# Reordered start-up (first input block, first weights, first projection group) and a shortened final-norm tail

A Trainium2 kernel in Tile, reviewed for correctness before it was run.

## The reference

~~~python
import math
import jax, jax.numpy as jnp
from jax import lax
import numpy as np
D_MODEL = 1024
BATCH = 1
SEQ = 512
DEPTH = 1
DEC_BATCH = 1
DEC_SEQ = 1024
PAST_LEN = 128
MIX_WIDTH = D_MODEL
ATT_WIDTH = MIX_WIDTH // 2
LRU_WIDTH = MIX_WIDTH - ATT_WIDTH
N_ATT_HEADS = 4
HEAD_DV = ATT_WIDTH // N_ATT_HEADS
HEAD_DK = HEAD_DV // 2
QK_WIDTH = N_ATT_HEADS * 2 * HEAD_DK
N_LRU_BLOCKS = 8
LRU_BLOCK = LRU_WIDTH // N_LRU_BLOCKS
CONV_W = 4
CONV_PAD_L = 2
RG_C = 8.0
D_FF = ((8 * D_MODEL // 3 + 255) // 256) * 256
IN_WIDTH = 2 * QK_WIDTH + ATT_WIDTH + 2 * LRU_WIDTH
Q_BLOCK = 128
NORM_EPS = 1e-6
kernel_name = "hymba_diffattn_rglru_encoder"
def rmsnorm(x, g):
    xf = x.astype(jnp.float32)
    y = xf * lax.rsqrt(jnp.mean(xf * xf, axis=-1, keepdims=True) + NORM_EPS)
    return (y * g.astype(jnp.float32)).astype(x.dtype)
def alibi_slopes(n):
    return jnp.asarray([2.0 ** (-8.0 * (h + 1) / n) for h in range(n)], dtype=jnp.float32)
def diff_attention(q, k, v, lam):
    B, S = q.shape[0], q.shape[1]
    nb = S // Q_BLOCK
    scale = 1.0 / math.sqrt(HEAD_DK)
    slopes = alibi_slopes(N_ATT_HEADS)
    qb = q.reshape(B, nb, Q_BLOCK, N_ATT_HEADS, 2, HEAD_DK).transpose(1, 0, 2, 3, 4, 5)
    starts = jnp.arange(nb, dtype=jnp.int32) * Q_BLOCK
    kpos = jnp.arange(S, dtype=jnp.int32)
    def block(args):
        qblk, start = args
        s = jnp.einsum('bqhmd,bkhmd->bhmqk', qblk, k,
                       preferred_element_type=jnp.float32) * scale
        qpos = start + jnp.arange(Q_BLOCK, dtype=jnp.int32)
        dist = jnp.abs(qpos[:, None] - kpos[None, :]).astype(jnp.float32)
        s = s - slopes[None, :, None, None, None] * dist[None, None, None]
        p = jax.nn.softmax(s, axis=-1)
        w = p[:, :, 0] - lam * p[:, :, 1]
        return jnp.einsum('bhqk,bkhd->bqhd', w.astype(v.dtype), v)
    o = lax.map(block, (qb, starts))
    return o.transpose(1, 0, 2, 3, 4).reshape(B, S, N_ATT_HEADS, HEAD_DV)
def centred_dwconv(x, w, b):
    S = x.shape[1]
    xp = jnp.pad(x, ((0, 0), (CONV_PAD_L, CONV_W - 1 - CONV_PAD_L), (0, 0)))
    out = xp[:, 0:S] * w[0]
    for j in range(1, CONV_W):
        out = out + xp[:, j:j + S] * w[j]
    return out + b
def _lin_combine(left, right):
    a1, b1 = left
    a2, b2 = right
    return a1 * a2, a2 * b1 + b2
def rg_lru(x, w_r, b_r, w_i, b_i, lam, reverse):
    B, S, W = x.shape
    xf = x.astype(jnp.float32)
    xb = xf.reshape(B, S, N_LRU_BLOCKS, LRU_BLOCK)
    r = jax.nn.sigmoid(jnp.einsum('bsnc,ncd->bsnd', xb, w_r.astype(jnp.float32)).reshape(B, S, W)
                       + b_r.astype(jnp.float32))
    i = jax.nn.sigmoid(jnp.einsum('bsnc,ncd->bsnd', xb, w_i.astype(jnp.float32)).reshape(B, S, W)
                       + b_i.astype(jnp.float32))
    log_a = -RG_C * r * jax.nn.softplus(-lam.astype(jnp.float32))
    a = jnp.exp(log_a)
    mult = jnp.sqrt(jnp.maximum(-jnp.expm1(2.0 * log_a), 1e-12))
    bterm = mult * (i * xf)
    _, h = lax.associative_scan(_lin_combine, (a, bterm), axis=1, reverse=reverse)
    return h
def encoder_layer(x, layer, norm_mix, w_in, conv_w, conv_b, w_rg, b_rg, w_ig, b_ig,
                  lru_lambda, lambda_q1, lambda_k1, lambda_q2, lambda_k2, subln_g,
                  w_out, norm_ffn, w_gate, w_up, w_down):
    B, S, _ = x.shape
    lam_init = 0.8 - 0.6 * math.exp(-0.3 * layer)
    h = rmsnorm(x, norm_mix)
    proj = h @ w_in
    q, k, v, xr, gate = jnp.split(
        proj, [QK_WIDTH, 2 * QK_WIDTH, 2 * QK_WIDTH + ATT_WIDTH,
               2 * QK_WIDTH + ATT_WIDTH + LRU_WIDTH], axis=-1)
    q = q.reshape(B, S, N_ATT_HEADS, 2, HEAD_DK)
    k = k.reshape(B, S, N_ATT_HEADS, 2, HEAD_DK)
    v = v.reshape(B, S, N_ATT_HEADS, HEAD_DV)
    f32 = jnp.float32
    lam = (jnp.exp(jnp.sum(lambda_q1.astype(f32) * lambda_k1.astype(f32)))
           - jnp.exp(jnp.sum(lambda_q2.astype(f32) * lambda_k2.astype(f32))) + lam_init)
    o = diff_attention(q, k, v, lam)
    o = rmsnorm(o, subln_g) * (1.0 - lam_init)
    o = o.reshape(B, S, ATT_WIDTH)
    xc = centred_dwconv(xr, conv_w, conv_b)
    hl = (rg_lru(xc, w_rg[0], b_rg[0], w_ig[0], b_ig[0], lru_lambda[0], False)
          + rg_lru(xc, w_rg[1], b_rg[1], w_ig[1], b_ig[1], lru_lambda[1], True))
    y_lru = hl.astype(x.dtype) * jax.nn.gelu(gate)
    x = x + jnp.concatenate([o.astype(x.dtype), y_lru], axis=-1) @ w_out
    h2 = rmsnorm(x, norm_ffn)
    x = x + (jax.nn.silu(h2 @ w_gate) * (h2 @ w_up)) @ w_down
    return x
def run_trunk(x, norm_mix, w_in, conv_w, conv_b, w_rg, b_rg, w_ig, b_ig, lru_lambda,
              lambda_q1, lambda_k1, lambda_q2, lambda_k2, subln_g, w_out, norm_ffn,
              w_gate, w_up, w_down, norm_final):
    for l in range(DEPTH):
        x = encoder_layer(x, l, norm_mix[l], w_in[l], conv_w[l], conv_b[l], w_rg[l], b_rg[l],
                          w_ig[l], b_ig[l], lru_lambda[l], lambda_q1[l], lambda_k1[l],
                          lambda_q2[l], lambda_k2[l], subln_g[l], w_out[l], norm_ffn[l],
                          w_gate[l], w_up[l], w_down[l])
    return rmsnorm(x, norm_final)
def setup_inputs(seed: int = 0) -> dict:
    key = jax.random.key(seed)
    ks = jax.random.split(key, 24)
    f32 = jnp.float32
    nrm = lambda k, shape, s: jax.random.normal(k, shape, f32) * s
    a8 = jax.random.uniform(ks[12], (DEPTH, 2, LRU_WIDTH), f32, 0.9, 0.999)
    a = a8 ** (1.0 / RG_C)
    lru_lambda = jnp.log(a) - jnp.log1p(-a)
    return {
        "x_prompt": nrm(ks[0], (BATCH, SEQ, D_MODEL), 1.0),
        "x_sample": nrm(ks[1], (DEC_BATCH, DEC_SEQ, D_MODEL), 1.0),
        "norm_mix": 1.0 + nrm(ks[2], (DEPTH, D_MODEL), 0.02),
        "w_in": nrm(ks[3], (DEPTH, D_MODEL, IN_WIDTH), D_MODEL ** -0.5),
        "conv_w": nrm(ks[4], (DEPTH, CONV_W, LRU_WIDTH), CONV_W ** -0.5),
        "conv_b": nrm(ks[5], (DEPTH, LRU_WIDTH), 0.02),
        "w_rg": nrm(ks[6], (DEPTH, 2, N_LRU_BLOCKS, LRU_BLOCK, LRU_BLOCK), LRU_BLOCK ** -0.5),
        "b_rg": nrm(ks[7], (DEPTH, 2, LRU_WIDTH), 0.02),
        "w_ig": nrm(ks[8], (DEPTH, 2, N_LRU_BLOCKS, LRU_BLOCK, LRU_BLOCK), LRU_BLOCK ** -0.5),
        "b_ig": nrm(ks[9], (DEPTH, 2, LRU_WIDTH), 0.02),
        "lru_lambda": lru_lambda,
        "lambda_q1": nrm(ks[10], (DEPTH, HEAD_DK), 0.1),
        "lambda_k1": nrm(ks[11], (DEPTH, HEAD_DK), 0.1),
        "lambda_q2": nrm(ks[13], (DEPTH, HEAD_DK), 0.1),
        "lambda_k2": nrm(ks[14], (DEPTH, HEAD_DK), 0.1),
        "subln_g": 1.0 + nrm(ks[15], (DEPTH, HEAD_DV), 0.02),
        "w_out": nrm(ks[16], (DEPTH, MIX_WIDTH, D_MODEL), MIX_WIDTH ** -0.5),
        "norm_ffn": 1.0 + nrm(ks[17], (DEPTH, D_MODEL), 0.02),
        "w_gate": nrm(ks[18], (DEPTH, D_MODEL, D_FF), D_MODEL ** -0.5),
        "w_up": nrm(ks[19], (DEPTH, D_MODEL, D_FF), D_MODEL ** -0.5),
        "w_down": nrm(ks[20], (DEPTH, D_FF, D_MODEL), D_FF ** -0.5),
        "norm_final": 1.0 + nrm(ks[21], (D_MODEL,), 0.02),
    }
def reference(x_prompt, x_sample, norm_mix, w_in, conv_w, conv_b, w_rg, b_rg, w_ig, b_ig,
              lru_lambda, lambda_q1, lambda_k1, lambda_q2, lambda_k2, subln_g, w_out,
              norm_ffn, w_gate, w_up, w_down, norm_final):
    y_prompt = run_trunk(x_prompt, norm_mix, w_in, conv_w, conv_b, w_rg, b_rg, w_ig, b_ig,
                         lru_lambda, lambda_q1, lambda_k1, lambda_q2, lambda_k2, subln_g,
                         w_out, norm_ffn, w_gate, w_up, w_down, norm_final)
    y_sample = run_trunk(x_sample, norm_mix, w_in, conv_w, conv_b, w_rg, b_rg, w_ig, b_ig,
                         lru_lambda, lambda_q1, lambda_k1, lambda_q2, lambda_k2, subln_g,
                         w_out, norm_ffn, w_gate, w_up, w_down, norm_final)
    return (y_prompt, y_sample)
_drawn_inputs = setup_inputs
def setup_inputs(seed=0):
    import zlib
    import numpy as np
    out = dict(_drawn_inputs(seed))
    spreads = {}
    factors = {'b_rg': 64.0,
     'b_ig': 45.076,
     'lambda_q1': 8.0,
     'lambda_k2': 2.803,
     'subln_g': 5.597,
     'norm_ffn': 4.578,
     'norm_final': 7.557}
    for name, (base, spread) in spreads.items():
        noise = np.random.default_rng([zlib.crc32(name.encode()), seed]).standard_normal(out[name].shape)
        drawn = base * np.exp(spread * noise) if base else spread * noise
        out[name] = __import__('jax').numpy.asarray(drawn.astype(out[name].dtype))
    for name, factor in factors.items():
        out[name] = (out[name] * factor).astype(out[name].dtype)
    return out
~~~

## The kernel before

This version passed the check below.

Parts that the change does not touch are left out, as marked.

~~~python
from contextlib import ExitStack
from itertools import cycle
import numpy as np
import concourse.bass as bass
import concourse.bacc as bacc
import concourse.tile as tile
from concourse import mybir
from concourse.bass_utils import run_bass_kernel_spmd
F32 = mybir.dt.float32
F32R = mybir.dt.float32r
I32 = mybir.dt.int32
F16 = mybir.dt.float16
AF = mybir.ActivationFunctionType
ALU = mybir.AluOpType
PSUM = bass.MemoryType.PSUM
DRAM = bass.MemoryType.DRAM
P = 128
D = 1024
KC = D // P
SEQ_P = 512
SEQ_S = 1024
BLK = 512
NH = 4
DK = 64
NF = 2816 // P
NP = NF // 2
EPS = 1e-6
LAM_INIT = 0.2
HALF = (P, BLK)
GELU_C = 0.7978845608028654
GELU_A = 0.044715
TABW = 1920
SLOPES = [2.0 ** (-8.0 * (h + 1) / NH) for h in range(NH)]
C_MIX, C_FFN, C_FIN, C_CW, C_CB, C_BR, C_BI, C_LAM, C_SUB = 0, 8, 16, 24, 40, 44, 52, 60, 68
NPAR = 69
N_RAW, AHEAD, LOOK, LOOK2, LOOK3, LOOK4, LATE = 3, 2, 5, 4, 4, 4, 2
M3, ATT, AL, TH, PG = 10, 17, 2, 4, 16
A1, A2, A3, A4, A5, A6, A7, A8, B1, B2, A9 = 40, 50, 0.05, 80, 180, 12, 290, 0.95, 17, 6, 120
F1, F2, F3, F4, F5, F6 = 0.3, 0.9, 0.3, 0.8, 0.3, 0.5
YV, YF, YL, YT = 1.0, 1.5, 3.0, 1.5
GRP, LB, FINE = 1, 5, 4
ORDER = 0, 4, 1, 5, 6, 7, 2, 3
SKEW = (0, 1)
WARM = 16
YG = 0.6
HP_RINGS = ("raw",) * 3 + ("pg",) * 3
def advance(main, total, *sides):
    done = 0.0
    debt = [0.0] * len(sides)
    for cost in main:
        done += cost
        for i, (gen, share, lo, hi) in enumerate(sides):
            while debt[i] < share * min(max((done / total - lo) / (hi - lo), 0.0), 1.0):
                try:
                    debt[i] += next(gen)
                except StopIteration:
                    debt[i] = float("inf")
def take(gen, n):
    for _ in range(n):
        yield next(gen)
def drain(gen):
    for _ in gen:
        pass
def build(tc, io, es):
    nc = tc.nc
    V, A, T = nc.vector, nc.scalar, nc.tensor
    def pool(stack, name, bufs=1, **kw):
        return stack.enter_context(tc.tile_pool(name=name, bufs=bufs, **kw))
    cp = pool(es, "const")
    pool(es, "edge_left").tile([P, 32], F32, name="edge_left")
    smp = pool(es, "small", 2)
    dram = pool(es, "dram", 1, space=DRAM)
    rings = {}
    es.enter_context(tc.tile_pool(name="edge", bufs=1, side="right")).tile([P, 56], F32, name="edge")
    def ring(stack, name, bufs, side="left"):
        p = pool(stack, name, bufs, side=side)
        rings[name] = lambda shape, n, dt=F32: p.tile(list(shape), dt, name=n, tag=name)
    def small(n, name, bufs=2):
        return smp.tile([P, n], F32, name=name, tag=name, bufs=bufs)
    banks = {}
    def psum(stack, **bufs):
        for name, n in bufs.items():
            banks[name] = pool(stack, "ps_" + name, n, space=PSUM)
    def bank(name, tag):
        return banks[tag].tile([P, BLK], F32, name=name, tag=tag)
    def bank2(name, shape):
        return banks["sc"].tile(shape, F32, name=name, tag="sc")
    ring(es, "raw", N_RAW)
    ring(es, "main", 17)
    ring(es, "w", 6)
    tabs = [dram.tile([P, TABW], F16, name=f"tab{h}") for h in range(NH)]
    par = cp.tile([P, NPAR], F32, name="par")
    nc.scalar.dma_start(par, io["par"])
    ident = cp.tile([P, P], F32, name="ident")
    nc.scalar.dma_start(ident, io["ident"])
    onesq = cp.tile([P, P], F32, name="onesq")
    V.memset(onesq, 1.0)
    ones = onesq[:, 0:1]
    warm = cp.tile([P, 1], F32, name="warm")
    A.activation(warm, ones, AF.Exp)
    neglam = cp.tile([P, 1], F32, name="neglam")
    subg = cp.tile([P, 1], F32, name="subg")
    hb = cp.tile([P, 16], F32, name="hb")
    n4sp = cp.tile([P, 8], F32, name="n4sp")
    p4sp = cp.tile([P, 8], F32, name="p4sp")
    def split(h, l, src, eng=V):
        A.copy(h, src)
        eng.tensor_tensor(l, src, h.bitcast(F32), ALU.subtract)
    def constants():
        for i in range(2):
            w = TABW // 2
            d32 = rings["att"]([P, w], "d32")
            nc.sync.dma_start(d32, io["dist"][:, i * w:(i + 1) * w])
            for hd in range(NH):
                d16 = rings["att"]([P, w], "d16", F16)
                A.mul(d16, d32, -8.0 * SLOPES[hd])
                nc.sync.dma_start(tabs[hd][:, i * w:(i + 1) * w], d16)
        lv = rings["att"]([P, 4, DK], "lv")
        nc.sync.dma_start(lv, io["lvec"])
        pr = rings["att"]([P, 2, DK], "pr")
        V.tensor_tensor(pr, lv[:, 0:4:2], lv[:, 1:4:2], ALU.mult)
        tmp = rings["att"]([P, 8, 8], "tmp")
        sm = tmp[:, 0, 0:2]
        V.tensor_reduce(sm, pr, mybir.AxisListType.X, ALU.add)
        ex = tmp[:, 1, 0:2]
        A.activation(ex, sm, AF.Exp)
        V.scalar_tensor_tensor(neglam, ex[:, 1:2], -LAM_INIT, ex[:, 0:1], ALU.add, ALU.subtract)
        V.tensor_scalar(subg, par[:, C_SUB:C_SUB + 1], 1.0 - LAM_INIT, None, ALU.mult)
        V.tensor_scalar(hb, par[:, C_BR:C_BR + 16], 0.5, None, ALU.mult)
        lam = par[:, C_LAM:C_LAM + 8]
        mx = tmp[:, 2]
        ab = tmp[:, 3]
        V.tensor_scalar(mx, lam, -1.0, 0.0, ALU.mult, ALU.max)
        V.scalar_tensor_tensor(ab, mx, 2.0, lam, ALU.mult, ALU.add)
        u = tmp[:, 4]
        A.activation(u, ab, AF.Exp, scale=-1.0)
        s = tmp[:, 5]
        V.tensor_scalar(s, u, 2.0, None, ALU.add)
        V.reciprocal(s, s)
        V.tensor_tensor(s, s, u, ALU.mult)
        s2 = tmp[:, 6]
        V.tensor_tensor(s2, s, s, ALU.mult)
        acc = tmp[:, 7]
        V.tensor_scalar(acc, s2, 1.0 / 15, 1.0 / 13, ALU.mult, ALU.add)
        for k in (11, 9, 7, 5, 3, 1):
            V.tensor_tensor(acc, acc, s2, ALU.mult)
            V.tensor_scalar(acc, acc, 1.0 / k, None, ALU.add)
        V.tensor_tensor(acc, acc, s, ALU.mult)
        V.scalar_tensor_tensor(acc, acc, 2.0, mx, ALU.mult, ALU.add)
        V.tensor_scalar(n4sp, acc, -4.0, None, ALU.mult)
        V.tensor_scalar(p4sp, acc, 4.0, None, ALU.mult)
    plan, ahead = [], []
    def fetch(n):
        while plan and len(ahead) < n:
            key = plan.pop(0)
            r = rings["raw"]([P, KC, P], "wr")
            nc.sync.dma_start(r, io[key[0]][key[1]].rearrange("p (k m) -> p k m", k=KC))
            h = rings["w"]([P, KC, P], "wh", F32R)
            l = rings["w"]([P, KC, P], "wl", F32R)
            A.copy(h, r)
            V.tensor_tensor(l, r, h.bitcast(F32), ALU.subtract)
            ahead.append((key, (h, l)))
    def load_w(name, i):
        fetch(AHEAD + 1)
        key, w = ahead.pop(0)
        assert key == (name, i), (key, name, i)
        return w
    def mm3(out, wh, wl, ah, al, first, last, more=False):
        T.matmul(out, lhsT=wh, rhs=ah, start=first, stop=False, skip_group_check=more)
        T.matmul(out, lhsT=wh, rhs=al, start=False, stop=False, skip_group_check=more)
        T.matmul(out, lhsT=wl, rhs=ah, start=False, stop=last, skip_group_check=more)
    class Block:
        def __init__(self, name, dt=F32, ring="main"):
            self.t = [rings[ring]([P, 2, BLK], f"{name}{i}", dt) for i in range(4)]
        def __getitem__(self, c):
            return self.t[c // 2][:, c % 2]
    class Ring:
        def __init__(self, gen, n):
            self.gen, self.n, self.q = gen, n, []
        def fill(self):
            while len(self.q) <= self.n:
                self.q.append(next(self.gen, None))
        def __next__(self):
            self.fill()
            return self.q.pop(0)
    def dense(out, w, act, order=tuple(range(KC))):
        for i, k in enumerate(order):
            mm3(out, w[0][:, k], w[1][:, k], act[0][k], act[1][k], i == 0, i == KC - 1)
    def rsqrt_cols(ve, n, who="m"):
        r = small(n, f"rs{who}{n}")
        t = small(n, f"rt{who}{n}")
        V.tensor_scalar(r.bitcast(I32), ve.bitcast(I32), -0.5, float(0x5F375A00), ALU.mult, ALU.add)
        V.tensor_tensor(t, r, r, ALU.mult)
        V.scalar_tensor_tensor(t, t, -0.5, ve, ALU.mult, ALU.mult)
        V.scalar_tensor_tensor(r, t, 1.5, r, ALU.add, ALU.mult)
        V.tensor_tensor(t, r, r, ALU.mult)
        V.tensor_tensor(t, t, ve, ALU.mult)
        V.scalar_tensor_tensor(t, t, -10.0 / 3, t, ALU.add, ALU.mult)
        V.scalar_tensor_tensor(r, t, 5.0, r, ALU.add, ALU.mult)
        return r
    def bcast_cols(tag, r, c0, who="m", n=4):
        bc = bank("bc", tag)
        for i in range(n):
            dg = small(P, "dg")
            V.tensor_scalar(dg, ident, r[:, c0 + i:c0 + i + 1], 0.375, ALU.mult, ALU.mult)
            T.matmul(bc[:, i * P:(i + 1) * P], lhsT=onesq, rhs=dg, start=True, stop=True)
        return bc[:, 0:n * P]
    def rms_rows(tag, x):
        acc = rings["mh"](HALF, "sqa")
        A.activation(acc, x[0], AF.Square)
        for c in range(1, KC):
            sq = rings["mh"](HALF, "sq")
            A.activation(sq, x[c], AF.Square)
            V.tensor_tensor(acc, acc, sq, ALU.add)
        return inv_rms(tag, acc)
    def inv_rms_cols(tag, acc, n=4):
        ss = bank("ss", tag)
        for i in range(n):
            T.matmul(ss[:, i:i + 1], lhsT=acc[:, i * P:(i + 1) * P], rhs=ones, start=True, stop=True)
        ve = small(n, f"ve{n}")
        V.tensor_scalar(ve, ss[:, 0:n], 1.0 / D, EPS, ALU.mult, ALU.add)
        return rsqrt_cols(ve, n)
    def inv_rms(tag, acc, n=4):
        return bcast_cols(tag, inv_rms_cols(tag, acc, n), 0, n=n)
    def chunks(dram, c, n=2):
        return dram[:, c * BLK:(c + n) * BLK].rearrange("p (c t) -> p c t", c=n)
    length = {"p": SEQ_P, "s": SEQ_S}
    qkv = {s: [dram.tile([P, n], F32, name=f"qkv{s}{i}") for i in range(12)] for s, n in length.items()}
    rowd = [dram.tile([SEQ_S // P, P], F32, name=f"row{i}") for i in range(NH - 1)]
    cat = {s: [dram.tile([P, n], F32, name=f"cat{s}{i}") for i in range(8)] for s, n in length.items()}
    acts, rows = {}, {}
    def load_block(b, other=None, xring="raw"):
        h, l = acts[b] = Block(f"xh{b}", F32R), Block(f"xl{b}", F32R)
        acc = rings["mh"](HALF, "sqa")
        pages = []
        def square(c):
            r = pages[c // 2][:, c % 2]
            sq = rings["mh"](HALF, "sq") if c else acc
            A.activation(sq, r, AF.Square)
            if c:
                V.tensor_tensor(acc, acc, sq, ALU.add)
        def load():
            i = len(pages)
            pages.append(rings[xring]([P, 2, BLK], "xc"))
            nc.sync.dma_start(pages[i], chunks(io["xt"][b], 2 * i))
        for c in range(KC):
            if c == 0 and other is not None:
                for i in range(4):
                    load()
                    if i == 0:
                        other()
            elif c % 2 == 0 and other is None:
                load()
            r = pages[c // 2][:, c % 2]
            g = par[:, C_MIX + c:C_MIX + c + 1]
            A.activation(h[c], r, AF.Copy, scale=g)
            V.scalar_tensor_tensor(l[c], r, g, h[c].bitcast(F32), ALU.mult, ALU.subtract)
            if b:
                square(c)
            yield 2.0
        if b == 0:
            for c in range(KC):
                square(c)
        r = inv_rms_cols("lru", acc)
        if b:
            yield YL
        bc = bcast_cols("lru", r, 0)
        rows[b] = rings["rows"](HALF, f"rms{b}")
        A.copy(rows[b], bc)
        yield 2.0
    def qkv_tiles(*heads):
        return [t for h in heads for t in (h, 4 + h, 8 + h)]
    def lru_tiles(*chunks):
        return [t for c in chunks for t in (12 + c, 16 + c)]
    IN_P = qkv_tiles(0, 1, 2, 3) + lru_tiles(0, 1, 2, 3)
    IN_S = sum((lru_tiles(i - 4) if i > 3 else qkv_tiles(i) for i in ORDER), [])
    def proj(s, blocks, tiles, ready):
        first = len(blocks) + GRP
        n = len(blocks) * BLK
        xr = None
        for t0 in [0] + list(range(first, len(tiles))):
            group = tiles[t0:t0 + (1 if t0 else first)]
            w, dst = {}, {}
            for m in group:
                w[m] = load_w("w_in", m)
                if m >= 16:
                    dst[m] = gt = rings["lru"]([P, n], "gt")
                elif m >= 12:
                    xr = rings["xr"]([P, SEQ_S + 32], f"xr{s}")
                    V.memset(xr[:, 0:2], 0.0)
                    V.memset(xr[:, n + 2:n + 3], 0.0)
                    dst[m] = xr[:, 2:n + 2]
            def scaled(pm, m, b):
                o = slice(b * BLK, (b + 1) * BLK)
                if m in dst:
                    V.tensor_tensor(dst[m][:, o], pm, rows[blocks[b]], ALU.mult)
                else:
                    ev = rings["mh"](HALF, "ev")
                    V.tensor_tensor(ev, pm, rows[blocks[b]], ALU.mult)
                    nc.scalar.dma_start(qkv[s][m][:, o], ev)
            late = []
            for b, blk in enumerate(blocks):
                for m in group:
                    pm = bank("pm", "mm")
                    dense(pm, w[m], acts[blk])
                    if blk in rows:
                        scaled(pm, m, b)
                    else:
                        late.append((pm, m, b))
                    yield 5.1
            for args in late:
                scaled(*args)
            done[s].update(group)
            if group[-1] >= 16:
                ready.append((group[-1] - 16, xr, gt))
    def lru(s, ready):
        n = length[s]
        nb = n // BLK
        z = n / SEQ_S
        for _ in range(4):
            while not ready:
                yield 0.5
            c, xr, gt = ready.pop(0)
            gr = rings["lh"]((P, 4, P), "gr")
            nc.sync.dma_start(gr, io["w_gates"][c].rearrange("p (k m) -> p k m", k=4))
            gh = rings["lh"]((P, 4, P), "gh", F32R)
            gl = rings["lh"]((P, 4, P), "gl", F32R)
            split(gh, gl, gr)
            xc = rings["lru"]([P, n], "xcv")
            def col(o):
                return par[:, o:o + 1]
            A.activation(xc, xr[:, 0:n], AF.Identity, scale=col(C_CW + 4 * c), bias=col(C_CB + c))
            for j in range(1, 4):
                V.scalar_tensor_tensor(xc, xr[:, j:j + n], col(C_CW + 4 * c + j), xc, ALU.mult, ALU.add)
                yield 1.5 * z
            xh = rings["lru"]([P, n], "xch", F32R)
            xl = rings["lru"]([P, n], "xcl", F32R)
            split(xh, xl, xc)
            yield 1.2 * z
            hs = []
            for dirs in ((0, 1),) if n == BLK else ((0,), (1,)):
                m = len(dirs)
                def tiles(name):
                    t = rings["lru"]([P, m, n], name)
                    return t, [t[:, i] for i in range(m)]
                t2, tr = tiles("tr")
                b2, bv = tiles("ti")
                for i, d in enumerate(dirs):
                    k = 4 * d + c
                    for b in range(nb):
                        w = slice(b * BLK, (b + 1) * BLK)
                        for t, g, o in ((tr, 0, 0), (bv, 1, 8)):
                            pr = bank("pr", "lru")
                            mm3(pr, gh[:, 2 * d + g], gl[:, 2 * d + g], xh[:, w], xl[:, w], True, True)
                            A.activation(t[i][:, w], pr, AF.Tanh, scale=0.5, bias=hb[:, k + o:k + o + 1])
                            yield YG
                a2, av = tiles("a")
                for i, d in enumerate(dirs):
                    k = 4 * d + c
                    A.activation(av[i], tr[i], AF.Exp, scale=n4sp[:, k:k + 1], bias=n4sp[:, k:k + 1])
                    A.activation(tr[i], tr[i], AF.Tanh, scale=p4sp[:, k:k + 1], bias=p4sp[:, k:k + 1])
                    V.scalar_tensor_tensor(bv[i], bv[i], 1.0, xc, ALU.add, ALU.mult)
                    for b in range(nb):
                        w = slice(b * BLK, (b + 1) * BLK)
                        sq = rings["lh"](HALF, "sqg")
                        A.activation(sq, av[i][:, w], AF.Square)
                        V.scalar_tensor_tensor(tr[i][:, w], sq, 1.0, tr[i][:, w], ALU.add, ALU.mult)
                    yield 2.0 * z
                A.activation(t2, t2, AF.Sqrt, scale=0.25)
# ... lines 370 to 391 left out
    def attention(s, done, vo):
# ... lines 393 to 395 left out
        for hd in range(NH):
# ... lines 397 to 399 left out
            nc.sync.dma_start(tab, tabs[hd])
            def both(i, n=n, w=slice(None)):
                r = two(n, "ld", ring="main")
                for m in range(2):
# ... lines 404 to 408 left out
            K = two(n, "kt", F32R)
# ... lines 410 to 426 left out
            def weights(j, pp, zs):
# ... lines 428 to 443 left out
                if j % 2:
                    yield from values(j // 2, wh, wl)
            def values(g, wh, wl):
                pv = bank("pv", "pv")
                for kc in range(nk):
# ... lines 449 to 523 left out
    LAST = (4, 5, 6, 7, 0, 1, 2, 3)
    PAIRS = (0, 1, 4, 5, 2, 3, 6, 7)
    def out_load(s, b, iring):
# ... lines 527 to 531 left out
        return act
    def out_proj(acts, blocks, tags, order=tuple(range(KC)), pages=None):
        sums = {}
        i = 0
# ... lines 536 to 558 left out
    xdram = [dram.tile([P, KC * BLK], F32, name=f"xd{b}") for b in range(3)]
    def norm_ffn(y, x, c, bc):
        V.scalar_tensor_tensor(y, x, par[:, C_FFN + c:C_FFN + c + 1], bc, ALU.mult, ALU.mult)
    hid = [dram.tile(list(HALF), F32, name=f"hid{f}") for f in range(NF)]
    hid_s = [[dram.tile(list(HALF), F32, name=f"hs{q}_{j}") for j in range(NP)] for q in range(7)]
    class Part:
        def __init__(self, name, ring, w):
            self.name, self.ring, self.w, self.h, self.l = name, ring, w, [], []
        def put(self, src, eng=None):
            n = 2 * BLK // self.w
            h, l = (rings[self.ring]([P, n, self.w], self.name + i, F32R) for i in "hl")
# ... lines 570 to 577 left out
    def weight_parts():
        for j in range(NP):
            for name in ("w_gate", "w_up"):
# ... lines 581 to 586 left out
                for i, src in enumerate((a11, s2, a12, s3, s1, a22, s2)):
# ... lines 588 to 597 left out
                    yield h[:, 0], h[:, 1]
    def product(out, w, act, first):
        for k in range(4):
            mm3(out, w[0][:, k], w[1][:, k], act.h[k], act.l[k], first and k == 0, k == 3, not first)
            if k % FINE == FINE - 1 and k < 3:
                yield 3 * FINE * act.w / 2400
    def pair_products(res, ws, acts, tag, uring, keep):
        B11, B12, B21, B22, T1, T2, T3, T4 = acts
        n = B11.w
# ... lines 607 to 638 left out
        yield cost
    def gate_up(ws, acts, put, tags, rs, keep):
        n = acts[0].w
        uring, tring = rs
        for j in range(NP):
# ... lines 644 to 652 left out
            put(j, four)
    def prompt_gate_up(act):
        for f in range(NF):
            banked = []
            for name in ("w_gate", "w_up"):
                w = load_w(name, f)
                out = bank("gu", "mm")
                for k in range(KC):
                    mm3(out, w[0][:, k], w[1][:, k], act[0][k], act[1][k], k == 0, k == KC - 1)
                    if k % 2:
                        yield 1.28
                banked.append(out)
            g, u = banked
            t = rings["mh"](HALF, "t")
            A.activation(t, g, AF.Tanh, scale=0.5)
            V.scalar_tensor_tensor(t, t, 1.0, g, ALU.add, ALU.mult)
            V.tensor_tensor(t, t, u, ALU.mult)
            nc.scalar.dma_start(hid[f], t)
    LO, HI, POOLED = range(4), range(4, KC), (2, 5)
    ALL, T0, T1 = slice(0, BLK), slice(0, BLK // 2), slice(BLK // 2, BLK)
    def low_parts():
        for f in range(NF):
            hr = rings["xh"](HALF, "hr")
            nc.sync.dma_start(hr, hid[f])
            hp = [rings["mh"](HALF, "hp", F32R) for _ in range(2)]
            split(*hp, hr)
            wr = rings["raw"]([P, KC, P], "wr")[:, 0:4]
            nc.sync.dma_start(wr, io["w_down"][f][:, 0:BLK].rearrange("p (k m) -> p k m", k=4))
            w = rings["w"]((P, 2, 4, P), "ws", F32R)
            split(w[:, 0], w[:, 1], wr)
            yield (w[:, 0], w[:, 1]), hp
    def down(parts, n, acc, new):
        for i in range(n - LATE + 1):
            items = [next(parts) for _ in range(1 if i < n - LATE else LATE)]
            for m in range(4):
                for k, (w, a) in enumerate(items):
                    mm3(acc[m], w[0][:, m], w[1][:, m], *a, new and i + k == 0, i + k == n - 1, not new)
                yield 0.64 * len(items)
    ready = {"p": [], "s": []}
    def chain(*gens):
        for g in gens:
            yield from g
    done = {"p": set(), "s": set()}
    scan = chain(lru("p", ready["p"]), lru("s", ready["s"]))
    att_p, att_s = attention("p", done, "main"), attention("s", done, "al")
    def w_in(tiles):
        return [("w_in", m) for m in tiles]
    w_out = [("w_out", m) for m in range(KC)]
    n = (B1 + B2 + 3 + GRP) // 2
    plan += w_in(IN_P + IN_S[:n]) + w_out + w_in(IN_S[n:])
    plan += [(w, f) for f in range(NF) for w in ("w_gate", "w_up")] + [("w_out", m) for m in PAIRS]
    left = es.enter_context(ExitStack())
    right = es.enter_context(ExitStack())
    ps = es.enter_context(ExitStack())
    psum(ps, mm=3, sc=1, pv=1, aux=1, lru=1)
    ring(left, "mh", 4)
    ring(left, "rows", 2)
    ring(right, "lru", 8, "right")
    ring(right, "lh", 5, "right")
    ring(right, "xr", 1, "right")
    top = right.enter_context(ExitStack())
    ring(top, "att", 10, "right")
    ring(top, "osq", 1, "right")
    spare = bank("spare", "lru")
    for _ in range(WARM):
        T.matmul(spare[:, 0:P], lhsT=onesq, rhs=onesq, start=True, stop=True)
    lb = load_block(0, lambda: fetch(1), "main")
    for _ in range(KC):
        next(lb)
    p = proj("p", [0], IN_P, ready["p"])
    for _ in range(1 + GRP):
        next(p)
    drain(lb)
    constants()
    advance(p, 92.0, (att_p, A1, 0.0, 1.0), (scan, A2, 0.6, 1.0), (load_block(1), 20.0, A3, 1.0))
    lb = load_block(2)
    for _ in range(LB):
        next(lb)
    p = proj("s", [1, 2], IN_S, ready["s"])
    for _ in range(2 + GRP):
        next(p)
        next(lb)
    drain(lb)
    advance(take(p, B1), 5.1 * B1, (att_p, A9, 0.0, 1.0), (scan, A4, 0.0, 1.0))
    drain(att_p)
    top.close()
    ring(top, "ip", 8, "right")
    ring(top, "xh", 2, "right")
    ring(top, "sums", 2, "right")
    ip = out_load("p", 0, "ip")
    advance(take(p, B2), 5.1 * B2, (scan, A5 * B2 / (38 - B1), 0.0, 1.0))
    *_, sums = out_proj([ip], [0], ("aux", "pv"))
    bc = inv_rms("pv", sums)
    W = BLK // 2
    def prompt_norm():
        for i in range(4):
            raws.append(rings["ip"]([P, 2, BLK], f"yp{i}"))
            nc.sync.dma_start(raws[i], chunks(xdram[0], 2 * i))
        for i in range(4):
            for q in range(2):
                norm_ffn(raws[i][:, q], raws[i][:, q], 2 * i + q, bc)
            yield 1.0
    raws = []
    tp = prompt_norm()
    rest = 38 - GRP - B1 - B2
    advance(p, 5.1 * rest, (scan, A5 * rest / (38 - B1), 0.0, 1.0), (tp, 5.0, 0.3, 0.8))
    drain(tp)
    drain(scan)
    top.close()
    right.close()
    ps.close()
    psum(ps, mm=3, sc=1, pv=1, aux=2)
    left.close()
    ring(left, "mh", M3)
    y = Block("yh", F32R), Block("yl", F32R)
    for i, r in enumerate(raws):
        split(y[0].t[i], y[1].t[i], r)
    ring(right, "att", ATT, "right")
    ring(right, "osq", 2, "right")
    ring(right, "al", AL, "right")
    for _ in range(A6):
        next(att_s)
    advance(prompt_gate_up(y), 44 * 4 * 1.28, (att_s, A7, 0.0, 1.0))
    drain(att_s)
    right.close()
    ring(right, "pg", PG, "right")
    ring(right, "xh", 4, "right")
    ring(right, "sums", 3, "right")
    b11, b21, b22, t4, t1, t2, t3 = parts_of(["pg"] * 2 + ["main"] * 4 + ["pg"], BLK)
    acts_s = [out_load("s", b, "pg") for b in range(2)]
    pages = {g: [None] * 4 for g in (1, 2)}
    *_, sum0, sum1 = out_proj(acts_s, (1, 2), ("aux",), PAIRS, pages)
    ys = [pages[g] for g in (1, 2)]
    def token_parts():
        for b, sums in enumerate((sum0, sum1)):
            r = inv_rms_cols("pv", sums)
            yield YT
            bc = bcast_cols("pv", r, 0)
            for i in (0, 2, 1, 3):
                for q in range(2):
                    norm_ffn(ys[b][i][:, q], ys[b][i][:, q], 2 * i + q, bc)
                yield 0.5
            if b == 0:
# ... lines 796 to 842 left out
    def high_page(j, i):
        if i == 0:
            high.append(rings["main" if j < 6 else "pg"]([P, 2, 4, P], f"whi{j}"))
        nc.sync.dma_start(high[j][:, i], io["w_down"][j + i * NP][:, BLK:D].rearrange("p (k m) -> p k m", k=4))
    xs, sums = {}, {}
    def load_x(b, i):
        xs.setdefault(b, []).append(rings["pg"]([P, 2, BLK], f"xr{b}{i}"))
        nc.sync.dma_start(xs[b][i], chunks(xdram[b], 2 * i))
    def x_chunk(b, m, tok):
        return xs[b][m // 2][:, m % 2, tok]
    def sample_loads():
        for q in range(7):
            for j in range(NP):
                if q < 2:
                    low_page(j, q)
                h = rings["mh"](HALF, "hr")
                nc.sync.dma_start(h, hid_s[q][j])
                if q == 0 and j % 2 == 0:
                    high_page(j // 2, 0)
                if q == 1 and j % 2 == 0 and j // 2 + 6 < NP:
                    high_page(j // 2 + 6, 0)
                if q == 2:
                    high_page(j, 1)
                if q in (1, 2, 3) and j in (2, 7):
                    load_x(*XLOAD.pop(0))
                yield h
    XLOAD = [(2, 0), (2, 1), (2, 2), (2, 3), (1, 2), (1, 3)]
    def pair(ring):
        w = rings[ring]((P, 2, 4, P), "ws", F32R)
        return w[:, 0], w[:, 1]
    order = cycle(HP_RINGS)
    def page():
        return rings[next(order)]([P, 2, BLK], "hp", F32R)
    def sample_parts():
        loads = Ring(sample_loads(), LOOK4)
        for q in range(7):
            for j in range(NP):
                loads.fill()
                a11, a12 = low[j][:, 0], low[j][:, 1]
                a21, a22 = (high[j][:, 0], high[j][:, 1]) if q else (None, None)
                if q == 1:
                    minus(a11, a11, a21)
                src = None
                if q in (2, 3):
                    src = rings["mh"]((P, 4, P), "s")
                if q == 2:
                    minus(src, a22, a11)
                elif q == 3:
                    V.tensor_tensor(src, a21, a22, ALU.add)
                elif q == 5:
                    V.tensor_tensor(a12, a12, a11, ALU.add)
                if src is None:
                    src = a11 if q in (0, 4) else a12 if q in (1, 5) else a22
                w = pair("w")
                split(*w, src)
                if q == 4:
                    minus(a12, a12, a22)
                hr = next(loads)
                hp = page()
                split(hp[:, 0], hp[:, 1], hr)
                yield w, (hp[:, 0], hp[:, 1])
    def add(b, ms, acc, tok=ALL, square=False, last=False):
        for m, a in zip(ms, acc):
            y = x_chunk(b, m, tok)
            V.scalar_tensor_tensor(y, a, 0.5, y, ALU.mult, ALU.add)
            if square:
                add_square(b, m, tok)
            if last and m in POOLED:
                A.mul(y, y, par[:, C_FIN + m:C_FIN + m + 1])
    def add_square(b, m, tok):
        key = b, tok.start
        sq = rings["xh" if key in sums else "sums"](HALF, "sqd")[:, 0:tok.stop - tok.start]
        A.activation(sq, x_chunk(b, m, tok), AF.Square)
        if key in sums:
            V.tensor_tensor(sums[key], sums[key], sq, ALU.add)
        else:
            sums[key] = sq
    def finish(b, tok, tag, last=False):
        n = (tok.stop - tok.start) // P
        r = inv_rms_cols(tag, sums[b, tok.start], n)
        yield YF
        bc = bcast_cols(tag, r, 0, n=n)
        yield 1.0
        if last:
            row = rings["xh"](HALF, "bcs")[:, tok]
            A.copy(row, bc)
        for c in range(KC):
            y = x_chunk(b, c, tok)
            if last and c in POOLED:
                nc.gpsimd.tensor_tensor(y, y, row, ALU.mult)
            else:
                V.scalar_tensor_tensor(y, y, par[:, C_FIN + c:C_FIN + c + 1], bc, ALU.mult, ALU.mult)
            if c % 2:
                (nc.sync if c % 4 == 1 else nc.scalar).dma_start(chunks(io["out"][b], c - 1)[:, :, tok], xs[b][c // 2][:, :, tok])
            yield 1.0
    def low_squares(tok):
        for m in LO:
            add_square(0, m, tok)
            if tok is T1 and m in POOLED:
                A.mul(x_chunk(0, m, tok), x_chunk(0, m, tok), par[:, C_FIN + m:C_FIN + m + 1])
            yield 1.0
    def set_x():
        sc = bank2("sc", [P, 2, BLK])
        return [sc[:, 0], sc[:, 1], bank("acc", "pv"), bank("acc", "aux")]
    def set_y():
        return [bank("acc", "mm") for _ in range(3)] + [bank("acc", "aux")]
    def high_parts():
        kept = {}
        for tok, fs in ((T0, range(NF)), (T1, range(NF)[::-1])):
            for i, f in enumerate(fs):
                hr = rings["mh"](HALF, "hr")[:, tok]
                nc.sync.dma_start(hr, hid[f][:, tok])
                if f not in kept:
                    w = pair("w" if tok is T0 and f < NP else "main")
                    split(*w, high[f % NP][:, f // NP])
                    if tok is T0 and f >= NP - 6:
                        kept[f] = w
                else:
                    w = kept[f]
                hp = page()[:, :, tok]
                split(hp[:, 0], hp[:, 1], hr)
                if tok is T0 and f in (NP, NP + 2, NP + 4, NP + 6):
                    load_x(0, (f - NP) // 2)
                yield w, (hp[:, 0], hp[:, 1])
# ... lines 967 to 969 left out
    X = set_x()
    drain(down(parts, NP, X, True))
    add(1, LO, X)
    Y = set_y()
    drain(down(parts, NP, Y, True))
    add(1, LO, Y, square=True)
    drain(down(parts, NP, X, False))
    add(2, LO, X)
    Z = set_y()
    drain(down(parts, NP, Z, True))
    add(2, HI, Z)
    drain(down(parts, NP, X, False))
    add(2, HI, X, square=True)
    drain(down(parts, NP, Z, False))
    add(2, LO, Z, square=True)
    parts2 = Ring(high_parts(), LOOK2)
    end = finish(2, ALL, "mm")
    advance(down(parts, NP, X, False), 28.0, (end, 9.0 + YF, F1, F2))
    drain(end)
    add(1, HI, X, square=True)
    Z = [t[:, T0] for t in set_y()]
    end = chain(finish(1, ALL, "pv"), low_squares(T0), low_squares(T1))
# ... lines 992 to 994 left out
    X = [t[:, T1] for t in set_x()]
# ... lines 996 to 1000 left out
_SHAPES = [("xt", (3, P, KC * BLK)), ("par", (P, NPAR)), ("ident", (P, P)),
# ... lines 1002 to 1004 left out
def kernel(**inputs):
# ... lines 1006 to 1036 left out
    io = {n: nc.dram_tensor(n, s, F32, kind="ExternalInput").ap() for n, s in _SHAPES}
    io["out"] = nc.dram_tensor("out", (3, P, KC * BLK), F32, kind="ExternalOutput").ap()
# ... lines 1039 to 1044 left out
~~~

## The change

The change shortens both ends of the kernel. At the start, the first weight tile is split in two halves between input chunks. The first projection group grows to four tiles, the fourth in the free `pv` bank, and the row-norm work is woven between the matmuls under a fixed ACT/DVE/PE order. At the end, the last two squares go to the PE as separate accumulands. The inverse RMS becomes one ACT Sqrt with an eps bias plus a reciprocal, and the broadcast is written to two banks so that the copy for GpSimd and the DVE scaling can start together.

~~~diff
--- before.py
+++ after.py
@@ -89,15 +89,17 @@
     ring(es, "main", 17)
     ring(es, "w", 6)
     tabs = [dram.tile([P, TABW], F16, name=f"tab{h}") for h in range(NH)]
     par = cp.tile([P, NPAR], F32, name="par")
-    nc.scalar.dma_start(par, io["par"])
+    nc.sync.dma_start(par, io["par"])
     ident = cp.tile([P, P], F32, name="ident")
     nc.scalar.dma_start(ident, io["ident"])
     onesq = cp.tile([P, P], F32, name="onesq")
     V.memset(onesq, 1.0)
     ones = onesq[:, 0:1]
-    warm = cp.tile([P, 1], F32, name="warm")
+    pad = cp.tile([P, 2], F32, name="pad")
+    warm, eps = pad[:, 0:1], pad[:, 1:2]
+    V.memset(eps, EPS)
     A.activation(warm, ones, AF.Exp)
     neglam = cp.tile([P, 1], F32, name="neglam")
     subg = cp.tile([P, 1], F32, name="subg")
     hb = cp.tile([P, 16], F32, name="hb")
@@ -149,8 +151,19 @@
         V.scalar_tensor_tensor(acc, acc, 2.0, mx, ALU.mult, ALU.add)
         V.tensor_scalar(n4sp, acc, -4.0, None, ALU.mult)
         V.tensor_scalar(p4sp, acc, 4.0, None, ALU.mult)
     plan, ahead = [], []
+    def first_halves():
+        key = plan.pop(0)
+        r = rings["raw"]([P, KC, P], "wr")
+        h = rings["w"]([P, KC, P], "wh", F32R)
+        l = rings["w"]([P, KC, P], "wl", F32R)
+        nc.sync.dma_start(r, io[key[0]][key[1]].rearrange("p (k m) -> p k m", k=KC))
+        yield
+        for o in (slice(0, KC // 2), slice(KC // 2, KC)):
+            split(h[:, o], l[:, o], r[:, o])
+        ahead.append((key, (h, l)))
+        yield
     def fetch(n):
         while plan and len(ahead) < n:
             key = plan.pop(0)
             r = rings["raw"]([P, KC, P], "wr")
@@ -182,10 +195,11 @@
                 self.q.append(next(self.gen, None))
         def __next__(self):
             self.fill()
             return self.q.pop(0)
-    def dense(out, w, act, order=tuple(range(KC))):
-        for i, k in enumerate(order):
+    def dense(out, w, act, order=tuple(range(KC)), part=range(KC)):
+        for i in part:
+            k = order[i]
             mm3(out, w[0][:, k], w[1][:, k], act[0][k], act[1][k], i == 0, i == KC - 1)
     def rsqrt_cols(ve, n, who="m"):
         r = small(n, f"rs{who}{n}")
         t = small(n, f"rt{who}{n}")
@@ -197,13 +211,13 @@
         V.tensor_tensor(t, t, ve, ALU.mult)
         V.scalar_tensor_tensor(t, t, -10.0 / 3, t, ALU.add, ALU.mult)
         V.scalar_tensor_tensor(r, t, 5.0, r, ALU.add, ALU.mult)
         return r
-    def bcast_cols(tag, r, c0, who="m", n=4):
+    def bcast_cols(tag, r, c0, who="m", n=4, factor=0.375):
         bc = bank("bc", tag)
         for i in range(n):
             dg = small(P, "dg")
-            V.tensor_scalar(dg, ident, r[:, c0 + i:c0 + i + 1], 0.375, ALU.mult, ALU.mult)
+            V.tensor_scalar(dg, ident, r[:, c0 + i:c0 + i + 1], factor, ALU.mult, ALU.mult)
             T.matmul(bc[:, i * P:(i + 1) * P], lhsT=onesq, rhs=dg, start=True, stop=True)
         return bc[:, 0:n * P]
     def rms_rows(tag, x):
         acc = rings["mh"](HALF, "sqa")
@@ -247,10 +261,12 @@
             if c == 0 and other is not None:
                 for i in range(4):
                     load()
                     if i == 0:
-                        other()
-            elif c % 2 == 0 and other is None:
+                        next(other)
+            elif c == 2 and other is not None:
+                next(other)
+            if c % 2 == 0 and other is None:
                 load()
             r = pages[c // 2][:, c % 2]
             g = par[:, C_MIX + c:C_MIX + c + 1]
             A.activation(h[c], r, AF.Copy, scale=g)
@@ -260,11 +276,12 @@
             yield 2.0
         if b == 0:
             for c in range(KC):
                 square(c)
+                if c % 4 == 3:
+                    yield 0.0
         r = inv_rms_cols("lru", acc)
-        if b:
-            yield YL
+        yield YL
         bc = bcast_cols("lru", r, 0)
         rows[b] = rings["rows"](HALF, f"rms{b}")
         A.copy(rows[b], bc)
         yield 2.0
@@ -273,17 +290,17 @@
     def lru_tiles(*chunks):
         return [t for c in chunks for t in (12 + c, 16 + c)]
     IN_P = qkv_tiles(0, 1, 2, 3) + lru_tiles(0, 1, 2, 3)
     IN_S = sum((lru_tiles(i - 4) if i > 3 else qkv_tiles(i) for i in ORDER), [])
-    def proj(s, blocks, tiles, ready):
-        first = len(blocks) + GRP
+    def proj(s, blocks, tiles, ready, first, tags={}):
         n = len(blocks) * BLK
         xr = None
         for t0 in [0] + list(range(first, len(tiles))):
             group = tiles[t0:t0 + (1 if t0 else first)]
             w, dst = {}, {}
             for m in group:
-                w[m] = load_w("w_in", m)
+                if len(blocks) > 1:
+                    w[m] = load_w("w_in", m)
                 if m >= 16:
                     dst[m] = gt = rings["lru"]([P, n], "gt")
                 elif m >= 12:
                     xr = rings["xr"]([P, SEQ_S + 32], f"xr{s}")
@@ -299,11 +316,18 @@
                     V.tensor_tensor(ev, pm, rows[blocks[b]], ALU.mult)
                     nc.scalar.dma_start(qkv[s][m][:, o], ev)
             late = []
             for b, blk in enumerate(blocks):
-                for m in group:
-                    pm = bank("pm", "mm")
-                    dense(pm, w[m], acts[blk])
+                for i, m in enumerate(group):
+                    if len(blocks) == 1:
+                        w[m] = load_w("w_in", m)
+                    pm = bank("pm", "mm" if t0 else tags.get(i, "mm"))
+                    if i in tags and not t0:
+                        dense(pm, w[m], acts[blk], part=range(KC // 2))
+                        yield 2.5
+                        dense(pm, w[m], acts[blk], part=range(KC // 2, KC))
+                    else:
+                        dense(pm, w[m], acts[blk])
                     if blk in rows:
                         scaled(pm, m, b)
                     else:
                         late.append((pm, m, b))
@@ -715,21 +739,30 @@
     ring(top, "osq", 1, "right")
     spare = bank("spare", "lru")
     for _ in range(WARM):
         T.matmul(spare[:, 0:P], lhsT=onesq, rhs=onesq, start=True, stop=True)
-    lb = load_block(0, lambda: fetch(1), "main")
-    for _ in range(KC):
+    with tc.manual_schedule(engines={mybir.EngineType.Activation, mybir.EngineType.DVE, mybir.EngineType.PE}):
+        lb = load_block(0, first_halves(), "main")
+        for _ in range(KC):
+            next(lb)
+        fetch(2)
         next(lb)
-    p = proj("p", [0], IN_P, ready["p"])
-    for _ in range(1 + GRP):
+        fetch(3)
+        next(lb)
+        p = proj("p", [0], IN_P, ready["p"], 4, {3: "pv"})
+        for _ in range(3):
+            next(p)
+        next(lb)
+        next(p)
+        next(lb)
         next(p)
     drain(lb)
     constants()
-    advance(p, 92.0, (att_p, A1, 0.0, 1.0), (scan, A2, 0.6, 1.0), (load_block(1), 20.0, A3, 1.0))
+    advance(p, 81.6, (att_p, A1, 0.0, 1.0), (scan, A2, 0.6, 1.0), (load_block(1), 20.0, A3, 1.0))
     lb = load_block(2)
     for _ in range(LB):
         next(lb)
-    p = proj("s", [1, 2], IN_S, ready["s"])
+    p = proj("s", [1, 2], IN_S, ready["s"], 2 + GRP)
     for _ in range(2 + GRP):
         next(p)
         next(lb)
     drain(lb)
@@ -905,28 +938,56 @@
         for m, a in zip(ms, acc):
             y = x_chunk(b, m, tok)
             V.scalar_tensor_tensor(y, a, 0.5, y, ALU.mult, ALU.add)
             if square:
-                add_square(b, m, tok)
+                add_square(b, m, tok, last and m >= KC - 2)
+        for m in ms:
             if last and m in POOLED:
+                y = x_chunk(b, m, tok)
                 A.mul(y, y, par[:, C_FIN + m:C_FIN + m + 1])
-    def add_square(b, m, tok):
+    def add_square(b, m, tok, apart=False):
         key = b, tok.start
+        if apart:
+            sq = rings["xh"](HALF, "sqd")[:, 0:tok.stop - tok.start]
+            A.activation(sq, x_chunk(b, m, tok), AF.Square)
+            if not isinstance(sums[key], list):
+                sums[key] = [sums[key]]
+            sums[key].append(sq)
+            return
         sq = rings["xh" if key in sums else "sums"](HALF, "sqd")[:, 0:tok.stop - tok.start]
         A.activation(sq, x_chunk(b, m, tok), AF.Square)
         if key in sums:
             V.tensor_tensor(sums[key], sums[key], sq, ALU.add)
         else:
             sums[key] = sq
     def finish(b, tok, tag, last=False):
         n = (tok.stop - tok.start) // P
-        r = inv_rms_cols(tag, sums[b, tok.start], n)
-        yield YF
-        bc = bcast_cols(tag, r, 0, n=n)
+        if last:
+            ss = bank("ss", tag)
+            accs = sums[b, tok.start]
+            for i in range(n):
+                for k, a in enumerate(accs):
+                    T.matmul(ss[:, i:i + 1], lhsT=a[:, i * P:(i + 1) * P], rhs=ones, start=k == 0,
+                             stop=k == len(accs) - 1)
+            r = small(n, f"ve{n}")
+            A.activation(r, ss[:, 0:n], AF.Sqrt, scale=1.0 / D, bias=eps)
+            V.reciprocal(r, r)
+            bc, bc2 = bank("bc", tag), bank("bc", tag)
+            for i in range(n):
+                dg = small(P, "dg")
+                V.tensor_scalar(dg, ident, r[:, i:i + 1], None, ALU.mult)
+                for t in (bc2, bc):
+                    T.matmul(t[:, i * P:(i + 1) * P], lhsT=onesq, rhs=dg, start=True, stop=True)
+            bc = bc[:, 0:n * P]
+            row = rings["xh"](HALF, "bcs")[:, 0:n * P]
+            A.copy(row, bc2[:, 0:n * P])
+        else:
+            r = inv_rms_cols(tag, sums[b, tok.start], n)
+            if tok is T0:
+                A.activation(warm, r[:, 0:1], AF.Sqrt)
+            yield YF
+            bc = bcast_cols(tag, r, 0, n=n)
         yield 1.0
-        if last:
-            row = rings["xh"](HALF, "bcs")[:, tok]
-            A.copy(row, bc)
         for c in range(KC):
             y = x_chunk(b, c, tok)
             if last and c in POOLED:
                 nc.gpsimd.tensor_tensor(y, y, row, ALU.mult)
~~~

## The check

The check is the build for the chip, then a run in the instruction-level simulator with its race detector on. The run must end, and the outputs must be finite and agree with the reference within bounds. The ways it can end:

A. it passes
B. a data race: two accesses to the same memory (SBUF, PSUM or DRAM) that nothing orders, a PSUM bank conflict among them
C. a semaphore race: a wait that different increments can meet, or an increment or clear that is not ordered with a wait and can change what the wait sees
D. deadlock or hang: instructions wait on each other for ever, whether the build finds the cycle, the simulator stops, or the run times out
E. NaN or inf turns up in an output or on the way
F. wrong values: finite, but they differ from the reference by more than the check allows
G. a read of memory that was never written or still holds another tile's data, or an access out of bounds
H. the build refuses the kernel: no space, an operand or instruction that the hardware rules do not allow, or a check of the builder such as low-precision accumulation
I. the chip stops the program with an error

## The review, before the run

**Fixed order at start-up.** A fixed program order deadlocks if a tile's first write needs a slot whose last reader is traced later, so each ring is counted.
- `w` has six slots. `first_halves`, `fetch(2)` and `fetch(3)` fill all six. Each later `load_w` in `proj("p")` adds one pair, after the `dense` of the tile popped before it has been traced. This holds because `w[m] = load_w(...)` moved inside the loop when `len(blocks) == 1`. The fourth pair needs tile 0's slots, the fifth tile 4's, the sixth tile 8's. No reader comes later.
- `raw` has three slots, and each tile is freed by its own split.
- `mh` has four: `sqa` plus rotating `sq`, each freed by the add after it, then one `ev`.
- `main` has 17, and block 0 takes 4 pages and 8 operand tiles.
- `mm` has three banks, held by the three late tiles. The fourth uses `pv`, and `scaled` reads it inside the section.
- `lru`: `spare` has no reader, then `ss`, then `bc`, with `ve` reading `ss` in between. `dg` has two slots, each freed by its matmul.

**Generator counts.** `load_block(0)` yields 8 chunks, two square halves, `YL`, then the row copy. The section calls `next(lb)` 8+1+1+1+1 times, and `first_halves` is advanced twice. `rows[0]` exists before the second half of the `pv` tile, so that tile is scaled at once. The other three go through `late` after the section. Weight keys are popped in `IN_P` order, so the assert in `load_w` holds.

**Split accumulation.** `part=range(KC // 2)` and then the rest keep `i == 0` and `i == KC - 1` as start and stop. The broadcast matmuls between them write the `lru` bank, so they cannot clear bits in `pv`.

**Advance totals.** Sixteen tiles remain, 16 × 5.1 = 81.6. `load_block(1)` costs 16, 3 and 2 against a share of 20, so it reaches 21 and sets `rows[1]`. The one-slot `xr` ring is a danger if the scan falls behind. The scan now has about 7.4 units of work traced by tile 13, against 6.6 before, and gains 7.8 per tile against 6.9. It is never later than in the version that passed.

**Sample projection.** `first` is passed as 2 + GRP = 3, the old value, and weights are still loaded at the head of each group.

**Final norm.** `HI` runs 4 to 7, so chunks 4 and 5 still add into `sums`, and 6 and 7 turn it into a list of three. No plain add follows. `xh` has four slots for two kept squares, the row and one temporary. The gamma multiply of chunk 5 is traced after its square. The old 0.375 undid the 8/3 factor of `rsqrt_cols`. The new r is exactly 1/sqrt(ss/D + eps), so dropping the factor is right.

`row` is now `[:, 0:n * P]`, 256 columns, all written before GpSimd reads them. `eps` and `warm` are different columns of `pad`, and `eps` is memset before use.

**Least trusted place.** In `ss`, columns 0 and 1 are accumulation groups of three matmuls in one bank. The Trainium skill's PSUM page says that a starting matmul clears the written-bits of the whole bank on its quadrants. If column 1's start ran before column 0's later terms, column 0 would lose part of its sum. In code order column 0 closes first, and same-bank matmuls within a tensor keep code order, so this closes.

The tag of the last `finish` is in omitted lines. While X holds `sc`, `pv` and one `aux`, the free tag is `mm`, whose three banks fit `ss`, `bc2` and `bc`. Even with one bank, both `bc2` matmuls could run first, since this part is not under the fixed order. ACT reads `bc2` and DVE reads `bc`; with `mm` these are different banks.

**Other.** `par` on the sync queue is an ordinary tracked load. The new `pad` replaces `warm` and adds no tile.

Chances: A 0.86, B 0.02, C 0.01, D 0.04, E 0.01, F 0.03, G 0.01, H 0.02, I 0.00.
Forecast: A

## The result

The version passed the check. It also gave the right result on a Trainium2 chip.

## Why

The check passed and the chip gave the right result. No earlier try and no run with a part left out is shown, so the reasons below come from the code.

**Slots at start-up.** `ring(es, "w", 6)` holds three pairs, and `first_halves`, `fetch(2)` and `fetch(3)` fill them. With one block, `w[m] = load_w("w_in", m)` now stands inside the tile loop. The fourth pair is therefore traced after the first tile's `dense`, the fifth after the second and the sixth after the third. Each new first write needs a slot whose last reader stands earlier in the code. Loading the whole group at its head would have put the fourth pair's writes before that reader. Whether that would jam is not run.

**Row norm against the matmuls.** `load_block(0)` yields twelve times: eight chunks, two halves of the squares, `YL`, and the row copy. The section calls `next(lb)` twelve times. The last call, which sets `rows[0]`, stands between the halves of the fourth tile, so that tile takes the `blk in rows` branch. The other three wait in `late` in the three `mm` banks.

**Split sum in `pv`.** `dense` takes `i` from `part` and still tests `i == 0` and `i == KC - 1`, so the start flag is given once. Had the second half counted from zero again, its start would have cleared the written-bits and overwritten the first half's sum, by the rule on the Trainium skill's PSUM page. On the chip the result would have been wrong values (not run). The broadcast matmuls in between write the `lru` bank.

**The total in `advance`.** Four of twenty tiles are now traced before `advance`, which leaves 16 × 5.1 = 81.6. `load_block(1)` must pass 19 units to reach its row copy, and its allowance rises to about 20. With the old 92.0 the ratio would end at 0.887 and the allowance at about 17.6. The generator would stop at 19, `rows[1]` would never be set, and `scaled` in the sample projection would fail on that key while the kernel is traced (not run).

**Final norm.** `rsqrt_cols` returns 8/3 of the inverse root: at convergence `t` is 1, and 1 − 10/3 + 5 = 8/3. The old 0.375 removed that factor. The Sqrt and `V.reciprocal` path has no such factor, and its `dg` line passes `None`. A kept 0.375 would have scaled the last half block (not run).

**Three accumulands.** Chunks 6 and 7 are appended to `sums[key]`, and no plain add follows them on that key in the printed lines. In `ss` the loop over `accs` is inside the loop over `i`, so column 0 closes before column 1 starts. With the loops exchanged, column 1's start would clear column 0's bits in the middle of its sum (not run).

**Squares before gamma.** The `POOLED` multiply now stands in a second loop after all `add_square` calls, so each square still reads the value without gamma.

**What is not settled.** Nothing printed says what `tc.manual_schedule` enforces beyond its name and engine list. The tag of the last `finish` call is in lines left out, so its bank count is inferred. How near any value comes to its bound is not shown.

## On a chip

For this version the chip run was made and was right. The Trainium skill's "ScalarE: Activation LUTs" gives Sqrt a loose generation budget of 65536 ULP, though it measured at most 58 ULP on [1,2). Whether the simulator models that table's error is not shown.

## The review in hindsight

The forecast was right. The steps that decided it were the counts: three weight pairs in `w` with each reload after the matching `dense`, twelve `next(lb)` calls against twelve yields, one start flag across the split sum, and 81.6 carrying `load_block(1)` to its row copy.

One step was looser than it read. "The new r is exactly 1/sqrt(ss/D + eps)" closes the missing 8/3 factor but not precision. The code replaced a DVE iteration by a table Sqrt, and the review never set the table's error against the check. At the measured 58 ULP the relative error is about 7e-6. The generation budget alone, about 0.8 per cent, would not have closed the point.

The opening rule, that a fixed order "deadlocks if a tile's first write needs a slot whose last reader is traced later", is also stronger than anything shown. If only each engine's own order is fixed, such a wait need not be a cycle: for one, the reader must in turn depend on the waiting write or on work held behind it. The code keeps the stricter form, so the conclusion stands.

## What to carry to other kernels

When generators are woven by shares of a total, recompute the total and count the yields whenever work moves out of the loop: a stale total can leave a generator short of the step that publishes its result. When a matmul sum is split in two, check that the start flag comes from the global index and that nothing else starts a group in that bank meanwhile. When an approximation is replaced, look for a hidden factor that a later line used to undo, and weigh the new function's precision separately.
